# A change to a kernel

A Trainium2 kernel in raw Bass. Each change is traced through the code before it is run; then its result is given, and at the end why.

## The inputs

From the reference program:

~~~python
D_MODEL = 1024
BATCH = 1
SEQ = 128
DEPTH = 2
DEC_BATCH = 1
DEC_SEQ = 512
PAST_LEN = 128
GRID_W = 64
N_EVEN = (DEPTH + 1) // 2
N_ODD = DEPTH // 2
A_DIM = D_MODEL // 2
A_GROUPS = 4
A_GROUP_DIM = A_DIM // A_GROUPS
CHUNK = 128
B_DIM = D_MODEL // 2
B_CONV = 31
C_DIM = D_MODEL // 2
C_HEAD_DIM = 64
C_HEADS = C_DIM // C_HEAD_DIM
DECAY_LORA = 64
ICLR_LORA = 64
GATE_LORA = 128
GN_EPS = 64e-5
HEAD_DIM = 64
D_HEADS = (D_MODEL // 2) // HEAD_DIM
D_KV_HEADS = 2
D_Q_DIM = D_HEADS * HEAD_DIM
D_KV_DIM = D_KV_HEADS * HEAD_DIM
ROPE_AXIS_DIM = HEAD_DIM // 2
ROPE_THETA = 10000.0
Q_BLOCK = 128
D_FF = 2816
FFN_CONV = 3
EPS = 1e-6
kernel_name = 'hybrid_dit_gmlp_conformer_rwkv7_gqa_step'
~~~

The reference program's inputs, by name, type and shape:

~~~text
x_prompt: float32 [1, 128, 1024]
x_sample: float32 [1, 512, 1024]
cache_k: float32 [1, 1, 128, 2, 64]
cache_v: float32 [1, 1, 128, 2, 64]
state_wkv_fwd: float32 [1, 1, 8, 64, 64]
state_wkv_bwd: float32 [1, 1, 8, 64, 64]
c: float32 [1, 1024]
c_ctx: float32 [1024]
mod_w: float32 [2, 1024, 6144]
mod_b: float32 [2, 6144]
norm1_g: float32 [2, 1024]
norm2_g: float32 [2, 1024]
w_out: float32 [2, 1024, 1024]
ffn_up: float32 [2, 1024, 5632]
ffn_conv_w: float32 [2, 3, 5632]
ffn_conv_b: float32 [2, 5632]
ffn_down: float32 [2, 2816, 1024]
final_g: float32 [1024]
ab_w_in: float32 [1, 1024, 2048]
a_vnorm_g: float32 [1, 512]
a_vnorm_b: float32 [1, 512]
a_ws: float32 [1, 4, 128, 128]
a_bs: float32 [1, 4, 128]
b_conv_w: float32 [1, 31, 512]
b_conv_b: float32 [1, 512]
b_norm_g: float32 [1, 512]
cd_w_in: float32 [1, 1024, 2304]
c_mu_rkv: float32 [1, 3, 512]
c_mu_wag: float32 [1, 3, 1024]
c_w0: float32 [1, 2, 512]
c_w1: float32 [1, 2, 1024, 64]
c_w2: float32 [1, 2, 64, 512]
c_a0: float32 [1, 2, 512]
c_a1: float32 [1, 2, 1024, 64]
c_a2: float32 [1, 2, 64, 512]
c_g1: float32 [1, 1024, 128]
c_g2: float32 [1, 128, 512]
c_k_k: float32 [1, 512]
c_k_a: float32 [1, 512]
c_r_k: float32 [1, 8, 64]
c_ln_g: float32 [1, 512]
c_ln_b: float32 [1, 512]
d_q_g: float32 [1, 64]
d_k_g: float32 [1, 64]
~~~

## The kernel

This version passes the check below. Parts that the changes do not touch are left out, as marked.

~~~python
from contextlib import ExitStack
import itertools
import numpy as np
import concourse.bass as bass
from concourse import mybir
from concourse.alu_op_type import AluOpType as ALU
F32 = mybir.dt.float32
F32R = mybir.dt.float32r
ACT = mybir.ActivationFunctionType
AX = mybir.AxisListType
P = 128
D = 1024
KD = D // P
CTX, LAT = 128, 512
T = CTX + LAT
NT = T // P
HALF = T // 2
DEPTH = 2
AD = 512
KA = AD // P
# ... lines 21 to 40 left out
CUTS = [(0, CTX, 0), (CTX, HALF, 1), (HALF, T, 1)]
# ... lines 42 to 44 left out
    at = 0
# ... lines 46 to 54 left out
CONST = {"ident": 0, "ones": P, "head_ones": 2 * P, "rope_perm": 3 * P}
# ... lines 56 to 60 left out
        self.eng, self.sem, self.n, self.turn = eng, sem, 0, None
# ... lines 62 to 70 left out
    def wait(self, but=0):
        if self.turn is None:
            self.eng.wait_ge(self.sem, self.n - but)
        else:
            self.eng.wait_ge(self.sem, self.turn * self.per + self.n - but)
def build(nc, io):
    ctx = ExitStack()
    with ctx:
        def sb(name, shape, dt=F32):
            return ctx.enter_context(nc.sbuf_tensor(name, shape, dt))
        def sem(name):
            return ctx.enter_context(nc.semaphore(name))
# ... lines 83 to 95 left out
        ps = ctx.enter_context(nc.psum_tensor("ps", [P, 8, 512], F32))
        ident = const[:, 0:P]
        ones = const[:, P:2 * P]
# ... lines 99 to 118 left out
        def pair(s):
            return ps[:, 2 * s:2 * s + 2, 0:HALF]
        def cut(s, a, b):
            return ps[:, 2 * s + a // HALF, a % HALF:a % HALF + b - a]
# ... lines 123 to 130 left out
        drained = [sem("drained0"), sem("drained1")]
        act_step, dve_step, pool_step = sem("act_step"), sem("dve_step"), sem("pool_step")
# ... lines 133 to 142 left out
        def take(pe, base, i, s):
            pe.wait_ge(w_in[s], i * 16 + 16 * (base + 1))
            pe.wait_ge(drained[s], i + base + 1)
# ... lines 146 to 149 left out
        BY_HALF = ((0, HALF), (HALF, T))
        def product_of_parts(base, s, ks, k_all, hi, lo, halves=BY_HALF, first=0, end=None):
            wh, wl = tile_parts(base, s)
            for h, (a, b) in enumerate(halves):
                for kk in ks:
                    m = slice(kk * P, (kk + 1) * P)
                    t = slice(a, b)
                    out = ps[:, 2 * s + h, 0:b - a]
# ... lines 158 to 161 left out
        def take_parts(pe, base, i, s):
            pe.wait_ge(lo_ready, i * 2 + (2 * split_pairs[base] + s + 1))
            pe.wait_ge(drained[s], i + base + 1)
# ... lines 165 to 179 left out
        def tile_hi(act, base, i, s):
            act.wait_ge(w_in[s], i * 16 + 16 * (base + 1))
            if not isinstance(i, int) or 2 * (base + i) + s >= 2:
                act.wait_ge(product, i * 2 + (2 * base + s - 1))
            nc.scalar.activation(tile_parts(base, s)[0][:, :], wslot[:, s, 0:tile_cols[base]], ACT.Copy).then_inc(hi_ready, 1)
# ... lines 185 to 188 left out
        def parts_act(act, base, n, use=None, then=None, st=None, per=0):
            with act.Fori(0, n // 2 - 1) as i:
                if st:
                    st.loop(i, per)
                for s in range(2):
                    tile_hi(act, base, i + 1, s)
# ... lines 195 to 198 left out
            for s in range(2):
                if then is not None:
                    tile_hi(act, then, 0, s)
# ... lines 202 to 215 left out
        sq = region(5120, KD, T)
        u = region(10240, KA, T)
        vtm = region(12800, NT, AD)
# ... lines 219 to 226 left out
        lnst = region(30576, NT, 6)
        lnmv = region(30606, NT, 2)
# ... lines 229 to 234 left out
        XA_HALVES = ((0, 2 + HALF), (2 + HALF, XA))
# ... lines 236 to 267 left out
        def mod_pe(pe, *js):
            for j in js:
# ... lines 270 to 273 left out
                for kk in range(2):
                    k = 2 * (j % TURN) + kk
                    for q in range(TURN):
                        last = nc.tensor.matmul(ps[32 * q:32 * q + 32, mod_bank(turn), 0:256], cvec[:, k, :], mod_slot(j)[:, kk, q, :],
                                                start=(k == 0), stop=(k == KD - 1), skip_group_check=True)
                last.then_inc(mod_used, 1)
        def mod_columns_pe(pe, turn):
            pe.wait_ge(mrow_ready, turn + 1)
            for b in range(2):
                last = nc.tensor.transpose(ps[:, mod_bank(turn), 256 + b * P:256 + (b + 1) * P], mrow[:, turn % 2, b * P:(b + 1) * P], ident)
            last.then_inc(mcol_ready, 1)
        def mod_act(act, turn):
# ... lines 286 to 288 left out
            nc.scalar.activation(mrow[:, turn % 2, :], ps[:, mod_bank(turn), 0:256], ACT.Copy).then_inc(mrow_ready, 1)
        def mod_dve(dve, st, turn):
# ... lines 291 to 293 left out
            cols = ps[:, mod_bank(turn), 256:512].rearrange("p (b q w) -> p q b w", b=2, q=TURN)
            bias = par[:, PAR["mod_b"] + 48 * layer + KD * i:PAR["mod_b"] + 48 * layer + KD * (i + 1)]
            for v in range(2):
                st(nc.vector.tensor_tensor(mod[:, KD * i:KD * (i + 1), v].rearrange("p (q b) -> p q b", q=TURN), cols[:, :, :, v],
                                           bias.rearrange("p (q b) -> p q b", q=TURN), ALU.add))
            st.wait()
            if i in (1, 4):
                n, name = ((0, "norm1"), (1, "norm2"))[i // 4]
                g = par[:, PAR[name] + KD * layer:PAR[name] + KD * (layer + 1)]
                for v in range(2):
                    st(nc.vector.scalar_tensor_tensor(out=amul[:, n, :, v], in0=mod[:, KD * i:KD * (i + 1), v], scalar=1.0,
                                                      in1=g, op0=ALU.add, op1=ALU.mult))
# ... lines 306 to 308 left out
        sq_ready, sum_ready, root_ready = sem("sq_ready"), sem("sum_ready"), sem("root_ready")
# ... lines 310 to 315 left out
        def root_act(act, turn, n, eps):
            warm(act, ACT.Sqrt)
            act.wait_ge(sum_ready, turn + 1)
# ... lines 319 to 323 left out
        def square_of_x(act, base, i, s, turn):
            act.wait_ge(drained[s], i + (base + 2))
            act.wait_ge(x_added, i * 2 + ((KD - 1) * turn + s + 1))
            nc.scalar.activation(x_sqs[turn][:, s, :], x[:, i * 2 + s, :], ACT.Square).then_inc(x_squared, 1)
        def add_square(pool, turn, i, s):
# ... lines 329 to 331 left out
            else:
                pool.wait_ge(x_added, i * 2 + ((KD - 1) * turn + s + 2))
                pool.tensor_tensor(x_sums[turn], x_sums[turn], x_sqs[turn][:, s, :], ALU.add).then_inc(x_added, 1)
# ... lines 335 to 347 left out
        def sum_of_x(pe, turn):
            pe.wait_ge(x_added, (KD - 1) * (turn + 1) + 2)
            for h in range(2):
                nc.tensor.matmul(ps[:, 4 + h, 0:HALF], ones, x_sums[turn][:, h * HALF:(h + 1) * HALF], start=True, stop=False)
            pe.wait_ge(x_squared, KD * (turn + 1))
            for h in range(2):
                last = nc.tensor.matmul(ps[:, 4 + h, 0:HALF], ones, x_sqs[turn][:, 1, h * HALF:(h + 1) * HALF], start=False, stop=True)
# ... lines 355 to 374 left out
        def chunk_of_xa(pe, stage):
            def chunk(kk):
                if kk == 4:
                    sum_of_x(pe, stage).then_inc(sum_ready, 1)
                pe.wait_ge(xa_ready, KD * stage + kk + 1)
            return chunk
        def last_product_pe(pe, base, k, hi, lo, turn, chunk, with_sum=True):
            def tile(i, s):
                take_parts(pe, base, i, s)
                product_of_parts(base, s, range(k), k, hi, lo).then_inc(product, 1)
            first_product(pe, base, k, hi, lo, chunk)
            tile(0, 1)
            with pe.Fori(1, KD // 2) as i:
                for s in range(2):
                    tile(i, s)
            if with_sum:
                sum_of_x(pe, turn).then_inc(sum_ready, 1)
        def rms_pe(pe, before, n):
            for k in range(n):
                pe.wait_ge(sq_ready, before + k + 1)
                for hh in range(2):
                    last = nc.tensor.matmul(ps[:, 4 + hh, 0:HALF], ones, sq[:, k, hh * HALF:(hh + 1) * HALF],
                                            start=(k == 0), stop=(k == n - 1))
            last.then_inc(sum_ready, 1)
        def rms_dve(dve, st, turn):
            dve.wait_ge(root_ready, turn + 1)
            st(nc.vector.reciprocal(rs[:, :], rs[:, :]))
            st.wait()
        BY_ACT = (2, 4, 6)
        BY_POOL = 5
        BY_DVE = tuple(k for k in range(KD) if k not in BY_ACT)
        h_dve, h_act = sem("h_dve"), sem("h_act")
        def adaln_act(act, turn, n, hi):
            mod, amul = mods[turn], amuls[turn]
            for k in range(KD):
                if k in BY_ACT:
                    at = len(BY_ACT) * turn + BY_ACT.index(k) + 1
                    act.wait_ge(xn_ready, at)
                    for a, b, v in GROUPS:
                        last = nc.scalar.activation(h[:, k, a:b], h[:, k, a:b], ACT.Identity, scale=amul[:, n, k, v:v + 1],
                                                    bias=mod[:, 3 * KD * n + k, v:v + 1])
                    last.then_inc(h_act, 1)
                    act.wait_ge(h_act, at)
                else:
                    act.wait_ge(h_dve, len(BY_DVE) * turn + BY_DVE.index(k) + 1)
                nc.scalar.activation(hi[:, k, :], h[:, k, :], ACT.Copy).then_inc(src_hi, 1)
        def chunk_of_h(pe, turn):
            before = (KD - BY_POOL + KD) * turn
            def chunk(kk):
                if kk < BY_POOL:
                    pe.wait_ge(src_lo["pool"], BY_POOL * turn + kk + 1)
# ... lines 426 to 431 stand in the diff
            return lambda kk: pe.wait_ge(src_lo["dve"], before + Y_ORDER.index(kk) + 1)
        def chunk_of_y1(pe):
            def chunk(kk):
                if kk < KD - 1:
                    pe.wait_ge(src_lo["pool"], 2 * BY_POOL + kk + 1)
                else:
                    pe.wait_ge(src_lo["dve"], 2 * (KD - BY_POOL) + KD + 1)
            return chunk
        def source_lo(eng, who, turn, a, hi, lo, ks):
            for k in ks:
                eng.wait_ge(src_hi, turn + k + 1)
                eng.tensor_tensor(lo[:, k, :], a[:, k, :], hi[:, k, :], ALU.subtract).then_inc(src_lo[who], 1)
        def normed_dve(dve, st, k):
            ins = nc.vector.tensor_tensor(h[:, k, :], x[:, k, :], rs[:, :], ALU.mult)
            if k in BY_ACT:
                ins.then_inc(xn_ready, 1)
            else:
                st(ins)
        def adaln_dve(dve, st, turn, n, normed=False):
            mod, amul = mods[turn], amuls[turn]
            for k in range(KD + 1):
                if k < KD and not normed:
                    normed_dve(dve, st, k)
                if k - 1 in BY_DVE:
                    st.wait(but=1 if k in BY_DVE and not normed else 0)
                    for a, b, v in GROUPS:
                        last = nc.vector.tensor_scalar(h[:, k - 1, a:b], h[:, k - 1, a:b], amul[:, n, k - 1, v:v + 1],
                                                       mod[:, 3 * KD * n + k - 1, v:v + 1], ALU.mult, ALU.add)
                    last.then_inc(h_dve, 1)
        def residual_of(dve, base, at, i, s):
            mod = mods[0 if base < cd["qk"] else 1]
            have(dve, base, i, s)
            for n, (a, b, v) in enumerate(CUTS):
                last = nc.vector.scalar_tensor_tensor(
                    out=x[:, i * 2 + s, a:b], in0=cut(s, a, b), scalar=mod[:, i * 2 + (at + s), v:v + 1],
                    in1=x[:, i * 2 + s, a:b], op0=ALU.mult, op1=ALU.add)
            last.then_inc(drained[s], 1)
        def residual_dve(dve, base, at):
            with dve.Fori(0, KD // 2) as i:
                for s in range(2):
                    residual_of(dve, base, at, i, s)
        sg_ready, sg_used = sem("sg_ready"), sem("sg_used")
        v_in, v_made, vtm_ready, vmul_ready, std_ready = sem("v_in"), sem("v_made"), sem("vtm_ready"), sem("vmul_ready"), sem("std_ready")
        var_ready, glu_ready, conv_ready, mix_ready = sem("var_ready"), sem("glu_ready"), sem("conv_ready"), sem("mix_ready")
        mix_used, yn_ready, pads_ready, ya_ready = sem("mix_used"), sem("yn_ready"), sem("pads_ready"), sem("ya_ready")
        bs_made, bs_ready, yb_ready = sem("bs_made"), sem("bs_ready"), sem("yb_ready")
        ab = {}
        GLU_TILES, U_TILES = 8, 4
        def ab_tiles():
            ab["glu"] = stream(io["ab_w"], 0, GLU_TILES, NARROW, split=True)
            ab["u"] = stream(io["ab_w"], GLU_TILES, U_TILES, NARROW)
            ab["out"] = stream(io["w_out"], 0, KD, NARROW, split=True)
        def ab_sp(sp):
            def tile(n):
                if n >= 2:
                    if n - 2 < GLU_TILES:
                        sp.wait_ge(lo_ready, n - 1)
                    elif n - 2 < GLU_TILES + U_TILES:
                        sp.wait_ge(product, n - 1)
                    else:
                        sp.wait_ge(lo_ready, n - 1 - U_TILES)
                src = io["ab_w"][n] if n < GLU_TILES + U_TILES else io["w_out"][n - GLU_TILES - U_TILES]
# ... lines 494 to 497 left out
            mod(*range(FIRST_TILES))
            tile(0)
            tile(1)
            for name, dst in (("ws_t", wsT), ("v_rows", vrow), ("bs_rows", bsg)):
                sp.dma_start(dst, io[name]).then_inc(loaded, 16)
            mod(8, 9, 10)
            for n in range(2, GLU_TILES):
                tile(n)
                mod(2 * n + 7, 2 * n + 8)
                if n == 3:
                    for hh in range(2):
                        ks = slice(KD // 2 * hh, KD // 2 * (hh + 1))
                        sp.dma_start(vw[:, ks, :], io["ab_v"][:, ks, :]).then_inc(v_in, 16)
            tile(8)
            mod(23, 24)
            tile(9)
            mod(*range(25, 37))
            tile(10)
            mod(37, 38)
            tile(11)
            mod(39, 40)
            tile(12)
            mod(41)
            tile(13)
            mod(42)
            tile(14)
            tile(15)
            mod(43, 44)
            tile(16)
            mod(45, 46)
            tile(17)
            mod(47)
            tile(18)
            tile(19)
        def ab_pe(pe):
            def products(base, i, s):
                take_parts(pe, base, i, s)
                product_of_parts(base, s, range(KD), KD, h_hi, h_lo).then_inc(product, 1)
            def glu_tile(n):
                if n == 0:
                    first_product(pe, ab["glu"], KD, h_hi, h_lo, chunk_of_h(pe, 0))
                else:
                    products(ab["glu"], n // 2, n % 2)
            def v_tile(t):
                if t >= 2:
                    pe.wait_ge(vtm_ready, t - 1)
                for k in range(KD):
# ... lines 545 to 568 stand in the diff
            def out_part(n, ks, wait_for):
                take_parts(pe, ab["out"], 0, n)
                for kk in ks:
                    if wait_for:
                        chunk_of_ycat(pe, 0)(kk)
                    last = product_of_parts(ab["out"], n, [kk], KD, y_hi, y_lo, first=KA, end=KA - 1)
                if KA - 1 in ks:
                    last.then_inc(product, 1)
            def out_tile(n):
                take_parts(pe, ab["out"], n // 2, n % 2)
                product_of_parts(ab["out"], n % 2, range(KD), KD, y_hi, y_lo).then_inc(product, 1)
            for n in range(GLU_TILES):
                glu_tile(n)
                if n % 2 == 0 and n:
                    mod_columns_pe(pe, n // 2 + 1)
                mod_pe(pe, 8 + 2 * n, 9 + 2 * n)
            pe.wait_ge(loaded, 16 * LOADS)
            pe.wait_ge(v_in, 32)
            for g in range(4):
                last = nc.tensor.matmul(ps[:, 5, g * P:(g + 1) * P], vrow[:, g * P:(g + 1) * P], wsT[:, g, :], start=True, stop=True)
            last.then_inc(bs_made, 1)
            for t in range(NT):
                if t == 1:
                    pe.wait_ge(bs_ready, 1)
                v_tile(t)
                if t % 2 == 0:
                    mod_columns_pe(pe, 5 + t // 2)
                mod_pe(pe, 24 + 2 * t, 25 + 2 * t)
            for n, js in enumerate(((34, 35), (36, 37), (38,), (39,))):
                u_tile(n)
# ... lines 599 to 618 stand in the diff
                out_tile(n)
                if n == 2:
                    mod_columns_pe(pe, 10)
                if n < 4:
                    mod_pe(pe, 40 + 2 * n, 41 + 2 * n)
# ... lines 624 to 631 stand in the diff
                have(act, glu, i, 0)
                act.wait_ge(sg_used, i + 1)
                nc.scalar.activation(sg.rearrange("p (a b) -> p a b", a=2), pair(0), ACT.Sigmoid).then_inc(sg_ready, 1)
                act.wait_ge(sg_ready, i + 1)
                act.sem_inc(drained[0], 1)
            def gelu_of_v(t):
                act.wait_ge(v_made, t + 1)
                nc.scalar.activation(vtm[:, t, :], ps[:, 4 + t % 2, :], ACT.Gelu_apprx_tanh).then_inc(vtm_ready, 1)
            def gelu_of_u(n):
                i, s = n // 2, n % 2
                have(act, ab["u"], i, s)
                nc.scalar.activation(u[:, n, :].rearrange("p (a b) -> p a b", a=2), pair(s),
                                     ACT.Gelu_apprx_tanh).then_inc(drained[s], 1)
            def squares_of_conv(pair):
                act.wait_ge(conv_ready, pair + 1)
                for k in (2 * pair, 2 * pair + 1):
                    for a, b, v in GROUPS:
                        last = square_act(act, sq[:, k, a:b], conv[:, k, a + PAD * v:b + PAD * v])
                    last.then_inc(sq_ready, 1)
            warm(act, ACT.Sigmoid)
            for i in range(GLU_TILES // 2):
                if i < GLU_TILES // 2 - 1:
                    tile_hi(act, glu, i + 1, 0)
                gate_of_glu(i)
                if i < GLU_TILES // 2 - 1:
                    tile_hi(act, glu, i + 1, 1)
                mod_act(act, 2 + i)
            warm(act, ACT.Gelu_apprx_tanh)
            for t in range(NT):
                gelu_of_v(t)
                if t % 2:
                    mod_act(act, 6 + t // 2)
            squares_of_conv(0)
            act.wait_ge(var_ready, 1)
            nc.scalar.activation(lnmv[:, :, 1], lnmv[:, :, 1], ACT.Sqrt, bias=eps_c[:, 0:1]).then_inc(std_ready, 1)
            warm(act, ACT.Gelu_apprx_tanh)
            gelu_of_u(0)
            mod_act(act, 8)
# ... lines 670 to 677 stand in the diff
            warm(act, ACT.Silu)
            for k in range(KA):
                if k == 2:
                    tile_hi(act, ab["out"], 0, 1)
                act.wait_ge(yn_ready, k + 1)
                nc.scalar.activation(ycat[:, KA + k, :], ycat[:, KA + k, :], ACT.Silu,
                                     scale=pcol("b_norm", k)).then_inc(yb_ready, 1)
                act.wait_ge(yb_ready, k + 1)
                nc.scalar.activation(y_hi[:, KA + k, :], ycat[:, KA + k, :], ACT.Copy).then_inc(src_hi, 1)
            for k in range(KA):
                act.wait_ge(ya_ready, k + 1)
                nc.scalar.activation(y_hi[:, k, :], ycat[:, k, :], ACT.Copy).then_inc(src_hi, 1)
            for n in range(KD):
                i, s = n // 2, n % 2
                if n < KD - 2:
                    tile_hi(act, ab["out"], i + 1, s)
                else:
                    tile_hi(act, ffn[0, 0, "up"], 0, s)
                square_of_x(act, ab["out"], i, s, 0)
                if n == 0:
                    act.wait_ge(mod_done, 6)
                xa_hi_of(act, 0, n)
                if n in (1, 3):
                    mod_act(act, 10 + n // 2)
        def ab_dve(dve, st):
            dve.sem_inc(sg_used, 1)
            def gated(i):
                have(dve, ab["glu"], i, 1)
                dve.wait_ge(sg_ready, i + 1)
                for a, b, v in CUTS:
                    o = PAD + a + PAD * v
                    last = nc.vector.tensor_tensor(glu[:, i, o:o + b - a], cut(1, a, b), sg[:, a:b], ALU.mult)
                last.then_inc(glu_ready, 1)
                dve.wait_ge(glu_ready, i + 1)
                dve.sem_inc(drained[1], 1)
                dve.sem_inc(sg_used, 1)
            def first_tap(k):
                st(nc.vector.tensor_scalar(conv[:, k, :], glu[:, k, 0:CONV], pcol("b_w", k), pcol("b_b", k), ALU.mult, ALU.add))
            def taps(n, firsts):
                st.wait()
                with dve.Fori(0, n) as i:
                    st.loop(i, len(firsts))
                    for k, first in firsts.items():
                        st.wait(but=len(firsts) - 1)
                        st(nc.vector.scalar_tensor_tensor(
                            out=conv[:, k, :], in0=glu[:, k, bass.ds(i + first, CONV)],
                            scalar=par[:, bass.ds(i * KA + (PAR["b_w"] + KA * first + k), 1)], in1=conv[:, k, :], op0=ALU.mult, op1=ALU.add))
                    st.end(n)
            def after_low_part_of(n):
                dve.wait_ge(lo_ready, n + 1)
            dve.wait_ge(pads_ready, 1)
            gated(0)
            after_low_part_of(3)
            first_tap(0)
            taps(6, {0: 1})
            after_low_part_of(4)
            taps(7, {0: 7})
            gated(1)
            mod_dve(dve, st, 2)
            after_low_part_of(5)
            first_tap(1)
            taps(3, {0: 14, 1: 1})
            after_low_part_of(6)
            taps(4, {0: 17, 1: 4})
            gated(2)
            mod_dve(dve, st, 3)
            after_low_part_of(7)
            taps(3, {0: 21, 1: 8})
            have(dve, ab["glu"], 3, 0)
            first_tap(2)
            taps(5, {0: 24, 1: 11})
            gated(3)
            mod_dve(dve, st, 4)
            dve.wait_ge(bs_made, 1)
            dve.wait_ge(loaded, 16 * LOADS)
            nc.vector.tensor_tensor(bsg.rearrange("p g q -> p (g q)"), ps[:, 5, :], bsg.rearrange("p g q -> p (g q)"),
                                    ALU.add).then_inc(bs_ready, 1)
            first_tap(3)
            taps(2, {0: 29, 1: 16})
            taps(4, {1: 18, 2: 1, 3: 1})
            mod_dve(dve, st, 5)
            taps(5, {1: 22, 2: 5, 3: 5})
            mod_dve(dve, st, 6)
            taps(4, {1: 27, 2: 10, 3: 10})
            st.wait()
            dve.sem_inc(conv_ready, 1)
            taps(4, {2: 14, 3: 14})
            for t in range(NT):
                dve.wait_ge(vtm_ready, t + 1)
                st(nc.vector.bn_stats(lnst[:, t, :], vtm[:, t, :]))
            st.wait()
            for t in range(NT):
                last = st(nc.vector.bn_aggr(lnmv[:, t, :], lnst[:, t, :]))
            st.wait()
            dve.sem_inc(var_ready, 1)
            mod_dve(dve, st, 7)
# ... lines 774 to 785 stand in the diff
                for a, b, v in GROUPS:
                    last = nc.vector.tensor_tensor(ycat[:, KA + k, a:b], conv[:, k, a + PAD * v:b + PAD * v], rs[:, a:b], ALU.mult)
                last.then_inc(yn_ready, 1)
            dve.wait_ge(bs_ready, 1)
            def y_lo_of(k):
                if k >= KA:
                    dve.wait_ge(mix_ready, 4)
                else:
                    dve.wait_ge(ya_ready, KA)
# ... lines 795 to 802 stand in the diff
                st.wait()
# ... lines 804 to 812 stand in the diff
                residual_of(dve, ab["out"], 2 * KD, n // 2, n % 2)
                xa_lo_of(dve, 0, n)
                if n in (3, 5):
                    mod_dve(dve, st, 10 + n // 4)
        def ab_pool(pool, st):
            pool.wait_ge(mod_used, FIRST_TILES)
            pool.memset(glu[:, :, :], 0.0).then_inc(pads_ready, 1)
            parts_pool(pool, ab["glu"], GLU_TILES)
            for s in range(2):
                tile_lo(pool, ab["out"], 0, s)
            last_parts_pool(pool, ab["out"], KD, 0, ffn[0, 0, "up"])
        mid_ready, tap_ready, sil_ready = sem("mid_ready"), sem("tap_ready"), sem("sil_ready")
        hid_ready, hid_split = sem("hid_ready"), sem("hid_split")
        hid_parts = sem("hid_parts")
        ffn = {}
        def ffn_tiles(layer):
            for half in range(2):
                ffn[layer, half, "up"] = stream(io["ffn_up"], 2 * (KF * layer + KH * half), 2 * KH, NARROW, split=True)
                ffn[layer, half, "down"] = stream(io["ffn_down"], KD * (2 * layer + half), KD, DEEP, split=True)
        def after_ffn_half(layer, half):
            return ffn[layer, 1, "up"] if half == 0 else cd["qk"] if layer == 0 else None
        def ffn_pe(pe, layer):
            for half in range(2):
                project_parts_pe(pe, ffn[layer, half, "up"], 2 * KH, KD, xa_hi, xa_lo,
                                 chunk=chunk_of_xa(pe, 2 * layer) if half == 0 else None, halves=XA_HALVES)
                done = KF * layer + KH * (half + 1) + 1
                def chunk(kk):
                    pe.wait_ge(hid_parts, done - KH + kk + 1)
                if half == 0:
                    project_parts_pe(pe, ffn[layer, half, "down"], KD, KH, hid_hi, hid_lo, chunk=chunk)
                else:
                    last_product_pe(pe, ffn[layer, half, "down"], KH, hid_hi, hid_lo, 2 * layer + 1, chunk, with_sum=(layer == 1))
        def ffn_act(act, st, layer):
            warm(act, ACT.Silu)
            for half in range(2):
                base, n0 = ffn[layer, half, "up"], KF * layer + KH * half
                cw, cb = PAR["conv_w"] + 6 * KF * layer + KH * half, PAR["conv_b"] + 2 * KF * layer + KH * half
                def use(i, s):
                    act.wait_ge(drained[s], i + (base + 2))
                    for a, b, v in GROUPS:
                        last = nc.scalar.activation(up[:, s, 1 + a + v:1 + b + v], up[:, s, 1 + a + v:1 + b + v], ACT.Identity,
                                                    bias=shift_of[:, s, v:v + 1])
                    st(last)
                    st.wait()
                    nc.scalar.activation(yv[:, s, :], up[:, s, 1:FFU - 1], ACT.Identity,
                                         scale=par[:, bass.ds(i + (cw + 2 * KF + s * KF), 1)],
                                         bias=par[:, bass.ds(i + (cb + s * KF), 1)]).then_inc(mid_ready, 1)
# ... lines 860 to 875 left out
        def ffn_dve(dve, st, layer):
# ... lines 877 to 879 left out
            for half in range(2):
# ... lines 881 to 887 left out
                with dve.Fori(0, KH) as i:
                    st.loop(i, 2)
                    for s in range(2):
                        have(dve, up_base, i, s)
                        nc.vector.tensor_copy(shift_of[:, s, :], ps[:, 2 * s, 0:2])
                        for a, b, v in CUTS:
                            at = 2 if a < HALF else -HALF
                            last = nc.vector.tensor_tensor(up[:, s, 1 + a + v:1 + b + v], ps[:, 2 * s + a // HALF, at + a:at + b],
                                                           rs[:, a:b], ALU.mult)
                        last.then_inc(drained[s], 1)
                        dve.wait_ge(mid_ready, i * 2 + (2 * n0 + s + 1))
                        st(nc.vector.scalar_tensor_tensor(out=yv[:, s, :], in0=up[:, s, 0:FFU - 2],
                                                          scalar=par[:, bass.ds(i + (cw + s * KF), 1)], in1=yv[:, s, :],
                                                          op0=ALU.mult, op1=ALU.add))
                        st.wait()
                        nc.vector.scalar_tensor_tensor(out=yv[:, s, :], in0=up[:, s, 2:FFU],
                                                       scalar=par[:, bass.ds(i + (cw + 4 * KF + s * KF), 1)], in1=yv[:, s, :],
                                                       op0=ALU.mult, op1=ALU.add).then_inc(tap_ready, 1)
# ... lines 906 to 941 left out
        probT = region(29440, 2, NT, P)
        vd = region(30720, NT, P)
# ... lines 944 to 950 left out
        rstd = region(38418, HEADS * NT)
# ... lines 952 to 982 left out
        def head_sums(pe, src, to):
            for hh in range(2):
                last = nc.tensor.matmul(ps[:, 2 * to + hh, 0:HALF], head_ones, src[:, hh * HALF:(hh + 1) * HALF],
                                        start=True, stop=True)
            return last
        def cd_pe(pe):
# ... lines 989 to 992 left out
            def squared(j):
                pe.wait_ge(drained[j % 2], base + j // 2 + 2)
# ... lines 995 to 997 left out
            def query_sums(q):
                squared(2 + q)
                pe.wait_ge(hroot_ready, 1)
                for t in range(NT):
                    at = 2 * (NT * q + t)
                    last = nc.tensor.matmul(ps[:, 4, at:at + 2], hsq[q % 2][:, t * P:(t + 1) * P], head_ones[:, 0:P:HD],
                                            start=True, stop=True)
                last.then_inc(hsum_ready, 1)
            def turned(j):
# ... lines 1007 to 1011 left out
                nc.tensor.matmul(ps[:, 6 + j % 2, 0:LAT], const[:, 3 * P:4 * P], qk[:, QK_OF[j], CTX:T], start=True,
                                 stop=True).then_inc(perm_ready, 1)
            def lora(m):
# ... lines 1015 to 1017 left out
                for k in range(KD):
                    pe.wait_ge(xmix_ready, KD * m + k + 1)
                    for hh in range(2):
                        last = nc.tensor.matmul(ps[:, 2 * s + hh, 0:HALF], w[:, k, :], xring[k][:, hh * HALF:(hh + 1) * HALF],
# ... lines 1022 to 1025 left out
            def values():
# ... lines 1027 to 1029 left out
                for t in range(NT):
                    for k in range(KD):
                        last = nc.tensor.matmul(ps[:, 4 + t // 4, t % 4 * P:(t % 4 + 1) * P], h[:, k, t * P:(t + 1) * P],
                                                w[:, k, :], start=(k == 0), stop=(k == KD - 1))
                last.then_inc(product, 1)
                pe.sem_inc(drained[1], 1)
# ... lines 1036 to 1062 left out
        def cd_act(act):
            base = cd["qk"]
            def shifted_key(j):
                n = QK_OF[j]
                act.wait_ge(drained[j], base + 2)
# ... lines 1068 to 1080 left out
            def evict(j):
# ... lines 1082 to 1086 left out
                nc.scalar.activation(halves_of(hsq[s]), pair(s), ACT.Square).then_inc(drained[s], 1)
# ... lines 1088 to 1090 left out
            def lora(m, dst, f):
                i, s = m // 2, m % 2
                have(act, cd["lora"], i, s)
                nc.scalar.activation(halves_of(dst), pair(s), f).then_inc(drained[s], 1)
            tile_hi(act, base, 1, 0)
            for k in range(KD):
                shifted_h(k)
                if k == 5:
                    tile_hi(act, base, 1, 1)
# ... lines 1100 to 1105 left out
            tile_hi(act, base, 2, 0)
            key_root(1)
            evict(3)
            tile_hi(act, base, 2, 1)
# ... lines 1110 to 1112 left out
            nc.scalar.activation(rstd, ps[:, 4, 0:HEADS * NT], ACT.Sqrt, bias=eps_c[:, 4:5]).then_inc(hroot_ready, 1)
# ... lines 1114 to 1116 left out
            tile_hi(act, cd["rkv"], 0, 0)
            have(act, cd["lora"], 1, 1)
            nc.scalar.activation(vd.rearrange("p t m -> p (t m)"),
                                 ps[:, 4:6, :].rearrange("p a b -> p (a b)")[:, 0:T], ACT.Copy).then_inc(vd_ready, 1)
            tile_hi(act, cd["rkv"], 0, 1)
# ... lines 1122 to 1125 left out
        def shift_sum(eng, st, out, a):
            n = a.shape[1]
            st(eng.tensor_tensor(out[:, :, 1:T - 1], a[:, :, 0:T - 2], a[:, :, 2:T], ALU.add))
# ... lines 1129 to 1133 left out
        def cd_dve(dve, st):
            def mixed(m, name):
                for k in range(KD):
                    if m and k < KD - 1:
                        dve.wait_ge(xmix_used, (KD - 1) * (m - 1) + k + 1)
                    elif m:
                        dve.wait_ge(product, 2 * cd["lora"] + m)
                    nc.vector.scalar_tensor_tensor(out=xring[k], in0=dh[:, k, :], scalar=pcol(name, k), in1=h[:, k, :],
                                                   op0=ALU.mult, op1=ALU.add).then_inc(xmix_ready, 1)
# ... lines 1143 to 1149 left out
            def rotate(j):
# ... lines 1151 to 1155 left out
                nc.vector.tensor_tensor(rtmp, ps[:, 6 + j % 2, 0:LAT], rope[:, 1, :], ALU.mult).then_inc(perm_read, 1)
                st.wait()
                dve.wait_ge(perm_read, j + 1)
                nc.vector.tensor_tensor(a, a, rtmp, ALU.add).then_inc(roped, 1)
# ... lines 1160 to 1164 left out
            def scaled_key(j):
                have(dve, cd["qk"], 0, j)
                nc.vector.tensor_copy(shift_of[:, j, :], ps[:, 2 * j, 0:2])
                for a, b, v in CUTS:
                    at = 2 if a < HALF else -HALF
                    last = nc.vector.tensor_tensor(qk[:, QK_OF[j], a:b], ps[:, 2 * j + a // HALF, at + a:at + b], rs[:, a:b], ALU.mult)
                last.then_inc(drained[j], 1)
# ... lines 1172 to 1178 left out
            nc.vector.tensor_scalar(keep_mu, mu, -1.0, 1.0, ALU.mult, ALU.add)
# ... lines 1180 to 1187 left out
            mixed(0, "mu_w")
# ... lines 1189 to 1193 left out
            mixed(1, "mu_a")
            rotate(2)
            rotate(3)
            mixed(2, "mu_g")
# ... lines 1198 to 1223 left out
        PAIRS = BLOCKS * NT
        def first_bank(n):
            return 2 + 3 * (n % 2)
        def middle(n, a, b):
            return ps[:, first_bank(n) + 1, a:b]
        def view(n, e):
            b = first_bank(n)
            if n % NT == 0:
                return ps[:, b + 2 * e, 0:P]
            return ps[:, b + e:b + e + 2, :].rearrange("p a b -> p (a b)")[:, 3 * P * e:3 * P * e + T]
# ... lines 1234 to 1242 left out
        def attn_pe(pe):
            base = cd["rkv"]
            wait = Waits(pe)
            def slot_is_free(j):
                pe.wait_ge(drained[(j - 1) % 2], base + (j - 1) // 2 + 2 if j else base + 1)
            def half_tile(j, hh):
                i, s = j // 2, j % 2
                if hh == 0:
# ... lines 1251 to 1255 left out
                out = ps[:, hh, 0:HALF]
                t = slice(hh * HALF, (hh + 1) * HALF)
# ... lines 1258 to 1262 left out
                if hh == 1:
# ... lines 1264 to 1270 left out
            def score(n):
                if n >= PAIRS:
                    return
                blk, t = n // NT, n % NT
                g = blk // 2
                b = first_bank(n)
                if n == 0:
                    pe.wait_ge(vd_ready, 1)
                    pe.wait_ge(drained[0], base + 1)
                    pe.wait_ge(drained[1], base + 1)
# ... lines 1281 to 1286 left out
                for e in range(2):
                    last = nc.tensor.matmul(ps[:, b + 2 * e, 0:keys.stop - keys.start], q[rows[e], :], qk[rows[e], KA + g, keys],
# ... lines 1289 to 1295 left out
            def turn(n):
                pe.wait_ge(p_ready, 2 * n + 2)
                for e in range(2):
                    for b in range(1 if n % NT == 0 else NT):
                        last = nc.tensor.transpose(view(n, e)[:, b * P:(b + 1) * P], prob[:, prob_slot(n, e), b * P:(b + 1) * P], ident)
                last.then_inc(pT_ready, 1)
            def output(n):
                blk, t = n // NT, n % NT
                vcols = slice(HD * (blk // 2), HD * (blk // 2) + HD)
                lat = [vd[:, 1 + b, vcols] for b in range(NT - 1)]
# ... lines 1306 to 1336 left out
        def attn_act(act):
            base = cd["rkv"]
            def evict(j):
# ... lines 1340 to 1346 left out
                nc.scalar.activation(halves_of(rkv[:, m, :]), pair(0), ACT.Identity, scale=keep_mu[:, m:m + 1]).then_inc(drained[s], 1)
                if j + 2 < RKV_TILES:
                    tile_hi(act, base, i + 1, s)
            def expo(n):
# ... lines 1351 to 1353 left out
                for e in range(2):
                    slot, w = prob_slot(n, e), P if n % NT == 0 else T
                    nc.scalar.activation(prob[:, slot, 0:w], view(n, e), ACT.Exp, bias=srow[:, slot, 0:1],
                                         scale=rstd[:, 2 * n + e:2 * n + e + 1], accum_out=srow[:, slot, 1:2]).then_inc(e_ready, 1)
            def copy(n):
                act.wait_ge(pT_ready, n + 1)
                for e in range(2):
                    if n % NT == 0:
# ... lines 1362 to 1401 left out
        def attn_dve(dve, st):
            base = cd["rkv"]
            ahead = UnitStart(dve, st, Waits(dve))
            def taps(j):
                s, m = j % 2, RKV_OF[j]
                dve.wait_ge(drained[s], base + j // 2 + 2)
                for to in (0, 2):
                    if to:
                        st.wait()
                    for a, b, v in GROUPS:
                        ins = nc.vector.scalar_tensor_tensor(out=rkv[:, m, a:b], in0=shifted[:, s, a + v + to:b + v + to],
                                                             scalar=half_mu[:, m:m + 1], in1=rkv[:, m, a:b], op0=ALU.mult, op1=ALU.add)
# ... lines 1414 to 1427 left out
            def norm(n):
                dve.wait_ge(e_ready, 2 * n + 2)
                w = P if n % NT == 0 else T
# ... lines 1431 to 1436 left out
            def out(n):
                blk, t = n // NT, n % NT
# ... lines 1439 to 1505 left out
        def number_entries():
            emptied = {"act": 0, "dve": 0}
            def add(key, who):
# ... lines 1509 to 1514 left out
            for n, names in todo:
                for name, who, banks in names:
                    for g in range(banks):
                        add((n, name, g), who)
                        if name[0] == "X" and name[1] != "T":
                            add((n, "XT" + name[1], g), who)
# ... lines 1521 to 1531 left out
        A, R, I, K, B = range(5)
# ... lines 1533 to 1553 left out
        def bank_of(key, w, chunks):
            return ps[:, entry[key][3] % RING, 0:w * chunks].rearrange("p (c m) -> p c m", m=w)
# ... lines 1556 to 1563 left out
        def half_bank(key):
            return ps[:, entry[key][3] % RING, 0:HALF]
        def by_chunk(bank):
            return bank.rearrange("p (c m) -> p c m", m=C)
        N_banks = [by_chunk(ps[:, 4 + g, 0:HALF]) for g in range(2)]
        W_banks = [by_chunk(ps[:, 6 + g, 0:HALF]) for g in range(2)]
        both_W = ps[:, 6:8, 0:HALF]
        def half(a, g):
            return a[:, g * HALF:(g + 1) * HALF]
# ... lines 1573 to 1755 left out
        def take_act(wait, key, out, src, f=ACT.Copy, **how):
# ... lines 1757 to 1775 left out
        def scan_act(act):
# ... lines 1777 to 1825 left out
            tile_hi(act, cd["out"], 0, 0)
            tile_hi(act, cd["out"], 0, 1)
# ... lines 1828 to 1838 left out
        class UnitStart:
            def __init__(self, dve, st, wait):
                self.dve, self.st, self.wait = dve, st, wait
            def scanned(self, n):
# ... lines 1843 to 1845 left out
                st(nc.vector.tensor_scalar(wbuf, wbuf, -0.5 * E_HALF, -0.5 * E_HALF, ALU.mult, ALU.add))
                st.wait()
                way = slice(None, None, 1 if d == 0 else -1)
                st(nc.vector.tensor_tensor_scan(gbuf[:, way], mask01[:, :], wbuf[:, way], 0.0, ALU.mult, ALU.add))
# ... lines 1850 to 1853 left out
            def rates(self, n):
                dve, st, wait = self.dve, self.st, self.wait
                wait(emptied["act"], entry[n - 1, "rate", 1][2])
                st(nc.vector.tensor_scalar(abuf, abuf, 0.5, 0.5, ALU.mult, ALU.add))
# ... lines 1858 to 1864 left out
            def keys_done(self, n):
# ... lines 1866 to 1868 left out
                nc.vector.scalar_tensor_tensor(out=kdbuf, in0=kdbuf, scalar=1.0, in1=rkv[:, KA + o, :], op0=ALU.add,
# ... lines 1870 to 1874 left out
                if d == 1:
                    st(ins)
                    st.wait()
                    ins = nc.vector.tensor_tensor(bonus, bonus, bacc, ALU.add)
# ... lines 1879 to 1890 left out
        def scan_dve(dve, st):
# ... lines 1892 to 1915 left out
            def y_add(n):
# ... lines 1917 to 1920 left out
                nc.vector.tensor_tensor(y, y, both_W, ALU.add).then_inc(y_read, 1)
# ... lines 1922 to 1926 left out
            def tail_mean(n, p):
                y = ycat1[:, p, :]
                wait(y_read, 2 * p + 2)
                for g in range(2):
                    key = (n, "mean", g)
                    wait(filled, entry[key][0] + 1)
                    nc.vector.scalar_tensor_tensor(out=half(y, g), in0=half_bank(key), scalar=-1.0 / HD, in1=half(y, g), op0=ALU.mult,
                                                   op1=ALU.add).then_inc(emptied["dve"], 1)
# ... lines 1935 to 1943 left out
            def tail_affine(p):
                y = ycat1[:, p, :]
                st.wait()
                st(nc.vector.tensor_scalar(y, y, pcol("ln_g", p), pcol("ln_b", p), ALU.mult, ALU.add))
            def tail_add(p):
# ... lines 1949 to 1951 left out
                st(nc.vector.tensor_tensor(y, y, rkv[:, KA + p, :], ALU.add))
# ... lines 1953 to 1958 left out
            def unit(n):
# ... lines 1960 to 2009 left out
                for g, (a, b) in enumerate(PAIRED):
# ... lines 2011 to 2013 left out
                    take_bank(key, flat(RM)[:, a:b, :], flat(ARIKB[d][:, :, R:K, :])[:, a:b, :], paired_bank(key), ALU.add)
# ... lines 2015 to 2028 left out
            st(nc.vector.scalar_tensor_tensor(out=bonus, in0=bonus, scalar=pcol("ln_b", HP - 1), in1=last_gate, op0=ALU.add, op1=ALU.mult))
# ... lines 2030 to 2037 left out
            nc.vector.tensor_tensor(y, y, bonus, ALU.add).then_inc(last_y, 1)
        def scan_pool(pool, st):
# ... lines 2040 to 2052 left out
            for n in range(len(UNITS)):
                d = UNITS[n][1]
                for name, got, ready in (("O1", SPB[:, :, 0, :], lt_ready), ("O2", ANX[:, :, 2, :], x0_ready)):
                    for g, (a, b) in enumerate(SINGLES):
                        wait(emptied["dve"], entry[n, name, b // 2 - 1][2])
                        pool.tensor_tensor(got[:, a:b, :], got[:, a:b, :], spread(eye, b - a), ALU.add).then_inc(ready, 1)
# ... lines 2059 to 2084 left out
        x_in = [sem(f"x_in{hh}") for hh in range(2)]
# ... lines 2086 to 2092 left out
        def _(sp):
            for name, dst in (("cvec", cvec[:, :, :]), ("const", const[:, :])):
                sp.dma_start(dst, io[name]).then_inc(start_in, 16)
            for hh in range(2):
                ks = slice(KD // 2 * hh, KD // 2 * (hh + 1))
                sp.dma_start(x[:, ks, :], io["x_fm"][:, ks, :]).then_inc(x_in[hh], 16)
            sp.dma_start(par[:, :], io["par"]).then_inc(par_in, 16)
            ab_sp(sp)
            at, before = ab["out"] + KD // 2, True
# ... lines 2102 to 2117 left out
        def _(pe):
            pe.sem_inc(drained[0], 1)
            pe.sem_inc(drained[1], 1)
            pe.wait_ge(start_in, 32)
            pe.wait_ge(silu_ready, 1)
            rms_pe(pe, 0, KD)
# ... lines 2124 to 2135 left out
        def _(act):
# ... lines 2137 to 2140 left out
            for k in range(KD):
                act.wait_ge(x_in[k // (KD // 2)], 16)
                square_act(act, sq[:, k, :], x[:, k, :]).then_inc(sq_ready, 1)
# ... lines 2144 to 2146 left out
            tile_hi(act, ab["glu"], 0, 0)
# ... lines 2148 to 2150 left out
            tile_hi(act, ab["glu"], 0, 1)
# ... lines 2152 to 2204 left out
        def _(pool):
# ... lines 2206 to 2209 left out
            tile_lo(pool, ab["glu"], 0, 0)
            source_lo(pool, "pool", 0, h, h_hi, h_lo, range(BY_POOL))
            tile_lo(pool, ab["glu"], 0, 1)
# ... lines 2213 to 2243 left out
def masks():
    i, j = np.arange(C)[:, None], np.arange(C)[None, :]
    one, unit = np.ones((C, C)), (i == j).astype(np.float32)
# ... lines 2247 to 2323 left out
    st = np.stack([a["state_wkv_fwd"][0, 0], a["state_wkv_bwd"][0, 0]]).reshape(2, HP, 2, HD, HD)
# ... lines 2325 to 2335 left out
~~~

## The check

Each version is built for the chip and then run in the instruction-level simulator with its race detector on. The run must end, and the outputs must be finite and agree with the reference within bounds. A version can fail by a data race, a semaphore race, a deadlock, NaN or inf, wrong values, a read of memory that it has not written, or a refusal by the build. The simulator fills memory that was never written with NaN and refuses most reads of bytes that still belong to an earlier tile. The race detector takes semaphore waits and drains, with what follows from them, as order. Queue order serves between TensorE's matmuls and transposes, except in the row-tile case below; on another engine it does not order a compute instruction's write after an earlier compute instruction's read, whatever the distance. It also counts as data races, when nothing orders them, two engines on one PSUM bank and 32-partition quadrant, reads included; two matmuls from different row tiles of one tiling mode into one bank and quadrant; and two Pool instructions in which different Q7 cores both read or both write the same 16 partitions, the cores being counted from each operand's start partition. A wait on an engine's compute instruction covers its earlier compute instructions. Most reads of SBUF or PSUM bytes last written under another tensor's name are refused, padding included.

## Change 1, to the kernel above

~~~diff
--- before.py
+++ after.py
@@ -426,6 +426,7 @@
                 else:
                     pe.wait_ge(src_lo["dve"], before + kk - BY_POOL + 1)
             return chunk
+        conv_sum = sem("conv_sum")
         Y_ORDER = [*range(KA, KD), *range(KA)]
         def chunk_of_ycat(pe, layer):
             before = (KD - BY_POOL) * (layer + 1) + KD * layer
@@ -545,24 +546,30 @@
                     last = nc.tensor.matmul(ps[:, 4 + t % 2, :], h[:, k, t * P:(t + 1) * P], vw[:, k, :],
                                             start=(k == 0), stop=(k == KD - 1))
                 last.then_inc(v_made, 1)
+            def sum_of_conv():
+                pe.wait_ge(vtm_ready, NT)
+                pe.wait_ge(conv_sum, 1)
+                for hh in range(2):
+                    last = nc.tensor.matmul(ps[:, 4 + hh, 0:HALF], ones, sq[:, 0, hh * HALF:(hh + 1) * HALF], start=True, stop=True)
+                last.then_inc(sum_ready, 1)
             def u_tile(n):
                 i, s = n // 2, n % 2
                 take(pe, ab["u"], i, s)
                 w = wslot[:, s, 0:NARROW].rearrange("p (k m) -> p k m", k=KD)
                 for hh in range(2):
+                    if n == U_TILES - 1 and hh:
+                        sum_of_conv()
                     for k in range(KD):
                         last = nc.tensor.matmul(ps[:, 2 * s + hh, 0:HALF], w[:, k, :], h[:, k, hh * HALF:(hh + 1) * HALF],
                                                 start=(k == 0), stop=(k == KD - 1))
                 last.then_inc(product, 1)
             def mix(g):
-                if g % 2 == 0:
-                    pe.wait_ge(drained[g // 2], ab["out"] + 1)
-                elif g == 1:
+                if g < 2:
+                    pe.wait_ge(drained[g], ab["out"] + 1)
+                elif g == KA - 1:
                     pe.wait_ge(root_ready, 2)
-                else:
-                    pe.wait_ge(mix_used, 2)
                 for t in range(NT):
-                    at = mix_bank(g) * 512 + t * P
+                    at = g * T + t * P
                     last = nc.tensor.matmul(ps[:, at // 512, at % 512:at % 512 + P], vtm[:, t, g * P:(g + 1) * P],
                                             wsT[:, g, :], start=True, stop=True)
                 last.then_inc(mix_ready, 1)
@@ -599,20 +606,16 @@
                 if n == 1:
                     mod_columns_pe(pe, 8)
                 mod_pe(pe, *js)
-                if n == 2:
-                    pe.wait_ge(vtm_ready, NT)
-                    rms_pe(pe, KD, KA)
             pe.wait_ge(vmul_ready, NT)
             for g in range(4):
                 mix(g)
             mod_columns_pe(pe, 9)
             mod_pe(pe, 40, 41)
-            pe.wait_ge(mix_used, 1)
+            pe.wait_ge(mix_used, 2)
             out_part(0, range(KA, KD), True)
-            pe.wait_ge(mix_used, 3)
+            pe.wait_ge(mix_used, 4)
             out_part(1, range(KA, KD), False)
             mod_pe(pe, 42, 43)
-            pe.wait_ge(mix_used, 4)
             out_part(0, range(KA), True)
             out_part(1, range(KA), False)
             for n in range(2, KD):
@@ -624,8 +627,6 @@
                 if n == 4:
                     mod_columns_pe(pe, 11)
             pe.wait_ge(root_ready, 2)
-        def mix_bank(g):
-            return (0, 4, 2, 4)[g]
         def ab_act(act, st):
             glu = ab["glu"]
             def gate_of_glu(i):
@@ -670,8 +671,8 @@
             gelu_of_u(1)
             squares_of_conv(1)
             gelu_of_u(2)
+            tile_hi(act, ab["out"], 0, 0)
             root_act(act, 1, KA, 0)
-            tile_hi(act, ab["out"], 0, 0)
             warm(act, ACT.Gelu_apprx_tanh)
             gelu_of_u(3)
             mod_act(act, 9)
@@ -774,12 +775,18 @@
             taps(13, {2: 18, 3: 18})
             st.wait()
             dve.sem_inc(conv_ready, 1)
+            dve.wait_ge(sq_ready, KD + 2)
+            st(nc.vector.tensor_tensor(sq[:, 0, :], sq[:, 0, :], sq[:, 1, :], ALU.add))
             dve.wait_ge(std_ready, 1)
             st(nc.vector.reciprocal(lnmv[:, :, 1], lnmv[:, :, 1]))
             st.wait()
             for t in range(NT):
                 nc.vector.tensor_scalar(vtm[:, t, :], vtm[:, t, :], lnmv[:, t, 0:1], lnmv[:, t, 1:2], ALU.subtract,
                                         ALU.mult).then_inc(vmul_ready, 1)
+            dve.wait_ge(sq_ready, KD + KA)
+            st(nc.vector.tensor_tensor(sq[:, 2, :], sq[:, 2, :], sq[:, 3, :], ALU.add))
+            st.wait()
+            nc.vector.tensor_tensor(sq[:, 0, :], sq[:, 0, :], sq[:, 2, :], ALU.add).then_inc(conv_sum, 1)
             mod_dve(dve, st, 8)
             rms_dve(dve, st, 1)
             for k in range(KA):
@@ -795,8 +802,8 @@
                 dve.wait_ge(src_hi, KD + Y_ORDER.index(k) + 1)
                 nc.vector.tensor_tensor(y_lo[:, k, :], ycat[:, k, :], y_hi[:, k, :], ALU.subtract).then_inc(src_lo["dve"], 1)
             for g in range(4):
-                dve.wait_ge(mix_ready, g + 1)
-                mixed = ps[:, mix_bank(g):mix_bank(g) + 2, :].rearrange("p a b -> p (a b)")[:, 0:T].rearrange("p (t q) -> p t q", q=P)
+                dve.wait_ge(mix_ready, min(g + 2, KA))
+                mixed = ps[:, 0:5, :].rearrange("p a b -> p (a b)")[:, g * T:(g + 1) * T].rearrange("p (t q) -> p t q", q=P)
                 st(nc.vector.scalar_tensor_tensor(out=ycat[:, g, :].rearrange("p (t q) -> p t q", q=P), in0=mixed,
                                                   scalar=pcol("v_norm", g), in1=bsg[:, g, :].unsqueeze(1).to_broadcast([P, NT, P]),
                                                   op0=ALU.mult, op1=ALU.add))
@@ -804,9 +811,9 @@
                 dve.sem_inc(mix_used, 1)
                 dve.wait_ge(drained[g % 2], ab["u"] + g // 2 + 2)
                 nc.vector.tensor_tensor(ycat[:, g, :], ycat[:, g, :], u[:, g, :], ALU.mult).then_inc(ya_ready, 1)
-                if g == 2:
-                    y_lo_of(KA)
-            for k in Y_ORDER[1:]:
+                if g:
+                    y_lo_of(KA + g - 1)
+            for k in Y_ORDER[KA - 1:]:
                 y_lo_of(k)
             mod_dve(dve, st, 9)
             for n in range(KD):
~~~

### Trace

1. The diff in order.
   - New semaphore `conv_sum`.
   - New `sum_of_conv` on PE: two matmuls on `sq[:, 0]` into banks 4 and 5, called between the halves of `u_tile(3)`.
   - `mix(g)` changes its waits and its columns, now `g * T + t * P`.
   - The `rms_pe(pe, KD, KA)` call goes, with its `vtm_ready` wait; the `mix_used` thresholds become 2 and 4.
   - `mix_bank` is removed.
   - ScalarE: `tile_hi(act, ab["out"], 0, 0)` moves before `root_act`.
   - VectorE: three adds in `sq`, with waits on `sq_ready` and an increment of `conv_sum`.
   - VectorE mix loop: waits `min(g + 2, KA)`, new slice of banks 0..4, and `y_lo_of(KA + g - 1)` for g = 1..3, then `Y_ORDER[3:]`.

2. `conv_sum` is incremented once, by the last add, and waited for once. No second incrementer exists.

3. The sum itself. `dve.wait_ge(sq_ready, KD + 2)` is 10: eight initial squares plus pair 0, whose increments ride on the last group of each k. The add rewrites `sq[:, 0]` under `st`. The `st.wait()` after the reciprocal covers it. Next comes the wait for 12, the add into `sq[:, 2]`, `st.wait()`, then `sq[:, 0] += sq[:, 2]`. Both of its inputs are complete on the semaphore, as the Trainium skill's Vector page requires for a read after write on one engine. The sum of four chunks stands in `sq[:, 0]`, the same total that four accumulating matmuls gave. Operands are SBUF float32, legal on VectorE.

4. Are banks 4 and 5 free in `sum_of_conv`? V tiles used `4 + t % 2`, and `pe.wait_ge(vtm_ready, NT)` waits for all five GELU reads. The bias product in bank 5 was read before `bs_ready`, waited for at t = 1. Each matmul has `start=True, stop=True`. `u_tile(3)` has a finished group in bank 2 and starts the next in bank 3, so no group is disturbed. `sum_ready` goes 1 to 2, which `root_act(act, 1, ...)` needs. `last` inside `sum_of_conv` is local; the product increment sits on the last matmul of hh = 1.

5. Can PE wait for ever in `u_tile(3)`? `conv_sum` needs squares pair 1, which ScalarE makes after `gelu_of_u(1)`, needing only `u_tile(1)`. `mod_act(8)` needs tiles up to 35, used after `u_tile(0)`. `std_ready` comes after pair 0 and `var_ready`, both before. `mod_dve(8)` stands after `conv_sum`, so it cannot hold it. No cycle.

6. The moved `tile_hi`. The out base is 6 in slot turns, from 8 glu and 4 u tiles. It waits `product >= 2*6 + 0 - 1 = 11`, which is `u_tile(2)`. Its weight is SP's `tile(12)`, which itself waits `product >= 11`; before it stand `mod(39, 40)`. PE has already issued `mod_pe` 38 before `u_tile(3)`, so old modulation slots are released without ScalarE's root. It therefore completes while PE may sit in `u_tile(3)`, and `root_act` follows. It reads `wslot` 0, while `u_tile(3)` reads slot 1. The address of `tile_parts` is left out; the printed lines show no overlap with `sq`. Pool's low part may also start sooner, on the same terms.

7. `mix` by columns, T = 640.
   - g = 0: 0..639, bank 0 and bank 1 columns 0..127.
   - g = 1: 640..1279, bank 1 from 128, bank 2 to 255.
   - g = 2: 1280..1919, bank 2 from 256, bank 3 to 383.
   - g = 3: 1920..2559, bank 3 from 384 and all of bank 4.

   Every start is a multiple of 128, so no matmul crosses a bank. Banks 0 and 1 are slot 0, freed by `drained[0] >= 7` (1 initial, 4 glu, 2 u). Banks 2 and 3 are freed by `drained[1] >= 7`, waited for at g = 1, the first to touch bank 2. Bank 4 was read by the square root, and g = 3 waits `root_ready` 2. Shared banks clear only `has_written` bits, not data, by the Trainium skill's PSUM page; all groups are single matmuls, so nothing accumulates wrongly.

8. Does VectorE read a bank that PE is writing? Read g = 0 waits 2 and touches banks 0, 1; PE may be at mix 2 or 3, banks 2..4. Read g = 1 waits 3 and touches 1, 2; mix 3 writes 3, 4. Reads g = 2 and 3 wait 4, when all mixing is complete. The `min(g + 2, KA)` wait closes precisely the shared-bank conflict.

9. The next writers. `out_part(0)` writes banks 0, 1 and waits `mix_used >= 2`; the increment follows `st.wait()`, so reads g = 0 and 1 are complete. Reads g = 2 and 3 do not touch those banks. `out_part(1)` writes 2, 3 and waits 4, after the last read. The later `sum_of_x` on bank 4 is behind that too. The deleted later wait for 4 is redundant.

10. Early `y_lo_of`. Order is 4, 5, 6 in the loop, then 7, 0, 1, 2, 3, equal to `Y_ORDER`, so PE's counts keep their meaning. For k >= KA it waits `mix_ready` 4 and `src_hi`. The place of `y_lo` is left out, but its two waits match upper chunks over `vtm` and lower over `u`. Upper chunks follow all `vtm` reads; lower ones keep `ya_ready` 4. So the still pending read of `u[:, 3]` at g = 3 is not touched on this evidence.

11. Deadlock around that loop. `y_lo_of(4)` at g = 1 waits `mix_ready` 4; no `mix` waits for `mix_used` any more. `y_lo_of(6)` at g = 3 needs ScalarE's k = 2, which first runs `tile_hi(act, ab["out"], 0, 1)`: product 12, given by `u_tile(3)`, and `tile(13)`, behind `mod(41)` only. Neither needs `out_part`. PE in `out_part(0)` waits for chunk 7, written after the loop, and VectorE needs nothing from PE by then.

12. Reuse of `sq`. VectorE's reads of chunks 1..3 precede `conv_sum`, then `sum_ready`, then `root_ready`; PE's read of chunk 0 precedes `sum_ready`. Any ScalarE or VectorE writer behind the root is ordered. The slice `ps[:, 0:5, :]` has 2560 columns and g = 3 ends at 2560, within bounds.

13. Weighing. The riskiest new access is VectorE's read of banks shared by adjacent mixes, closed by `dve.wait_ge(mix_ready, min(g + 2, KA))`. What remains is unseen placement of the weight parts. A pass is forecast.

Verdict before the run: it passes the check (chance of passing: 85 in 100).

### Result

The version passed the check. It also gave the right result on a Trainium2 chip.

## Why change 1 passed

A near version failed with a data race:

~~~text
PsumBankConflict: PSUM bank conflict (core 0): DVE READ(ps) and the earlier PE WRITE(ps) both use PSUM bank 1, partitions 0-31, and nothing orders them: the earlier instruction is PE instruction #856 and engine DVE is only synchronized with PE instructions through #853.
Prior Instruction I-1548 :  PE Matmult out=[dt.float32@ps_set+896:[[4096, 128], [1, 128]]] in=[dt.float32@arena_set+25968:[[38528, 128], [1, 128]], dt.float32@arena_set+13952:[[38528, 128], [1, 128]]] start_tensor_calc=True stop_tensor_calc=True tile_size=(128, 128) tile_position=(0, 0) 
[cut]
~~~

From that version to this one:

~~~diff
--- before.py
+++ after.py
@@ -803,5 +803,5 @@
                 nc.vector.tensor_tensor(y_lo[:, k, :], ycat[:, k, :], y_hi[:, k, :], ALU.subtract).then_inc(src_lo["dve"], 1)
             for g in range(4):
-                dve.wait_ge(mix_ready, g + 1)
+                dve.wait_ge(mix_ready, min(g + 2, KA))
                 mixed = ps[:, 0:5, :].rearrange("p a b -> p (a b)")[:, g * T:(g + 1) * T].rearrange("p (t q) -> p t q", q=P)
                 st(nc.vector.scalar_tensor_tensor(out=ycat[:, g, :].rearrange("p (t q) -> p t q", q=P), in0=mixed,
~~~

The packed layout could break most easily. `at = g * T + t * P`, with T = 640, makes neighbouring mixes share a bank: g = 0 ends in bank 1 at column 127 and g = 1 starts there at column 128. VectorE reads g = 0 over banks 0 and 1. `dve.wait_ge(mix_ready, min(g + 2, KA))` holds that read until mix 1 is complete. Read 1 waits for 3 because mix 2 shares bank 2, and reads 2 and 3 wait for 4.

The near version kept `dve.wait_ge(mix_ready, g + 1)`. Its message names a PE write at `ps_set+896`, in bank 1. That is 640 + 2 * 128, so g = 1, t = 2. VectorE was synchronized through #853 and the write was #856, three instructions later. That fits a read released by mix 0 alone, so the read is likely g = 0; its operand is cut off.

The deciding rule is in the check and the message: two engines on one bank and quadrant need an order, even at disjoint columns. The Trainium skill's PSUM page states the same hazard for the chip. On the PE side, `pe.wait_ge(drained[g], ab["out"] + 1)` and `pe.wait_ge(root_ready, 2)` free the banks before they are written.

The trace in hindsight. The forecast was right. Step 8 decided it, on the bank split in step 7. It checked reads 0 and 1 against the mixes still running and named the wait that the near version lacks. The recount agrees: thresholds 2, 3, 4, 4; `product` 11 and 12 for the two `tile_hi` calls; `drained` 7; y order 4, 5, 6, 7, 0, 1, 2, 3. 

Steps 6, 10 and 12 rested partly on left-out lines: the placement of the weight parts and `y_lo`, the release of modulation slots, and later writers of `sq`. The pass settles these for the simulator's run; the chip run gave the right result.

To carry over. When PSUM outputs are packed so that neighbours share a bank and quadrant, check that each reader waits for every matmul group writing any bank and quadrant it reads, not only for the group that made its columns, unless that group itself waits for the reader.
